# A change to a kernel

A Trainium2 kernel in Tile. Each change is traced through the code before it is run; then its result is given, and at the end why.

## The inputs

From the reference program:

~~~python
D_MODEL = 1024
BATCH = 1
SEQ = 256
DEPTH = 2
CTX_LEN = 256
GRID_W = 64
N_HEADS = 8
QK_NOPE_DIM = 128
QK_ROPE_DIM = 64
V_HEAD_DIM = 128
Q_LORA_RANK = 256
KV_LORA_RANK = 256
ROPE_BASE = 10000.0
Q_BLOCK = 128
MLA_SCALE = (QK_NOPE_DIM + QK_ROPE_DIM) ** -0.5
MLA_WIDTH = N_HEADS * V_HEAD_DIM
S5_WIDTH = 1024
S5_GROUP = 16
S5_GROUPS = S5_WIDTH // S5_GROUP
S5_STATE = 64
DT_MIN = 1e-3
DT_MAX = 1e-1
D_FF = 2816
FFN_RESIDUAL_WEIGHT = 0.5
N_ADA = 9
EPS = 1e-6
IN_SPLITS = (Q_LORA_RANK, KV_LORA_RANK, QK_ROPE_DIM, S5_WIDTH, D_MODEL)
IN_COLS = Q_LORA_RANK + KV_LORA_RANK + QK_ROPE_DIM + S5_WIDTH + 2 * D_MODEL
kernel_name = "hybrid_mla_s5_macaron_dit"
~~~

The reference program's inputs, by name, type and shape:

~~~text
x: float32 [1, 256, 1024]
c: float32 [1, 1024]
ctx: float32 [1, 256, 1024]
c_ctx: float32 [1024]
ada_w: float32 [2, 1024, 9216]
ada_b: float32 [2, 9216]
norm_pre: float32 [2, 3, 1024]
norm_post: float32 [2, 3, 1024]
ffn_w_gate: float32 [2, 2, 1024, 2816]
ffn_w_up: float32 [2, 2, 1024, 2816]
ffn_w_down: float32 [2, 2, 2816, 1024]
w_in: float32 [2, 1024, 3648]
q_norm: float32 [2, 256]
w_uq: float32 [2, 256, 1536]
kv_norm: float32 [2, 256]
w_ukv: float32 [2, 256, 2048]
w_o_mla: float32 [2, 1024, 1024]
s5_a_re: float32 [2, 2, 64, 64]
s5_a_im: float32 [2, 2, 64, 64]
s5_log_dt: float32 [2, 2, 64]
s5_b_re: float32 [2, 2, 64, 64, 16]
s5_b_im: float32 [2, 2, 64, 64, 16]
s5_c_re: float32 [2, 2, 64, 16, 64]
s5_c_im: float32 [2, 2, 64, 16, 64]
s5_d: float32 [2, 1024]
glu_w: float32 [2, 1024, 1024]
glu_b: float32 [2, 1024]
w_o_s5: float32 [2, 1024, 1024]
w_out: float32 [2, 1024, 1024]
~~~

## The kernel

This version passes the check below. Parts that the changes do not touch are left out, as marked.

~~~python
from contextlib import ExitStack
import numpy as np
import concourse.bass as bass
import concourse.tile as tile
from concourse import mybir
F32 = mybir.dt.float32
F32R = mybir.dt.float32r
I32 = mybir.dt.int32
AF = mybir.ActivationFunctionType
ALU = mybir.AluOpType
PSUM = bass.MemoryType.PSUM
DRAM = bass.MemoryType.DRAM
L = 2
# ... lines 14 to 25 stand in the diff
    return bass.AP(tensor=a.tensor, offset=a.offset + extra, ap=[list(a.ap[0])] + [list(d) for d in dims])
def _f(t):
    return t.bitcast(F32)
# ... lines 29 to 35 left out
        lead = segs[i][:1] if i < len(segs) - 1 else segs[i]
# ... lines 37 to 41 left out
class Trunk:
    def __init__(self, tc, ctx, io):
# ... lines 44 to 50 left out
        self.wp = pool("weights")
# ... lines 52 to 58 stand in the diff
        self.n += 1
        return f"{p}{self.n}"
# ... lines 61 to 68 stand in the diff
        return self.pp.tile([128, 512], F32, name=self.name("acc"), tag="acc", bufs=3)
    def aux(self):
# ... lines 71 to 78 stand in the diff
            while f[0] <= self.now:
                try:
                    d = next(f[2])
                except StopIteration:
                    self.fillers.remove(f)
                    break
# ... lines 85 to 140 stand in the diff
        nc.tensor.matmul(out, hi, rl, start=False, stop=False, skip_group_check=shared)
        nc.tensor.matmul(out, lo, rh, start=False, stop=stop, skip_group_check=shared)
# ... lines 143 to 145 left out
    def split(self, src, n=512, hi=None, lo=None, scale=None):
        hi = self.blk(n, F32R, "hi") if hi is None else hi
        lo = self.blk(n, F32R, "lo") if lo is None else lo
        self.nc.scalar.activation(hi, src, AF.Copy)
        self.nc.vector.tensor_tensor(lo, src, _f(hi), op=ALU.subtract)
        return hi, lo
    def part(self, t, h):
        if t.shape[-1] == 256:
            return t.rearrange("p (s k) -> p s k", s=8)
# ... lines 155 to 170 stand in the diff
        nc.vector.tensor_tensor(w, y, y, op=ALU.mult)
        nc.vector.tensor_tensor(w, w, v, op=ALU.mult)
# ... lines 173 to 203 stand in the diff
        tiles = {}
        nxt = 0
        def load(upto):
# ... lines 207 to 213 stand in the diff
                nxt += 1
        tail = []
        def finish(l, m, h, row):
            tp = self.aux()[:, 0:128]
            nc.tensor.transpose(tp, row, self.ident)
            c = m * 8 + h * 4
            nc.vector.tensor_tensor(_ap(self.mods[l], c * 2, [[2, 4], [1, 2]]), _ap(tp, 0, [[32, 4], [1, 2]]),
                                    _ap(self.adab, l * 72 + c, [[1, 4], [0, 2]]), op=ALU.add)
# ... lines 222 to 231 stand in the diff
                                 w[:, j * 128:(j + 1) * 128], start=False, stop=False, skip_group_check=True)
# ... lines 233 to 239 stand in the diff
        yield
# ... lines 241 to 244 left out
        while not all(self.have.get((l, m)) for m in (3 * s, 3 * s + 1)):
            next(self.ada)
        A = self.const([128, 16], name="cA")
# ... lines 248 to 253 left out
    def make_gcoef(self, l, s, weight):
# ... lines 255 to 257 left out
        G = self.const([128, 16], name="cG")
        g = self.npost[:, (l * 3 + s) * 8:(l * 3 + s) * 8 + 8].unsqueeze(2).to_broadcast([128, 8, 2])
        v = self.modv(l, 3 * s + 2).rearrange("p (b r) -> p b r", r=2)
        o = G.rearrange("p (b r) -> p b r", r=2)
# ... lines 262 to 275 stand in the diff
                for j in range(LEAD):
                    if len(ws) == j:
                        ws.append(self.wget())
# ... lines 279 to 285 stand in the diff
        for _ in range(n):
            if next(self.ada, 0) == 0:
                return
# ... lines 289 to 291 left out
        nc.vector.tensor_tensor(sg, sg, pu, op=ALU.mult)
        nc.scalar.activation(out[0], sg, AF.Copy)
        nc.vector.tensor_tensor(out[1], sg, _f(out[0]), op=ALU.subtract)
    def ffn(self, l, f, xonly, nrm, nxt):
# ... lines 296 to 302 left out
        def evac(h, j, bank):
            if j not in g:
# ... lines 305 to 316 stand in the diff
                pg, pu_ = self.acc()[:, 0:n], self.acc()[:, 0:n]
# ... lines 318 to 344 left out
        for h in ((1,) if xonly else (0, 1)):
            u = 0
            for ob in range(NB):
                po = self.acc()[:, 0:256]
                for k in range(len(seg)):
                    if u // 8 == len(ws):
                        ws.append(self.wget())
                    rhs = tuple(self.part(t, h) for t in g[seg[k]])
                    self.mm3(po, ws[u // 8], u % 8, rhs, k == 0, k == len(seg) - 1)
# ... lines 354 to 365 stand in the diff
        xo = last
        n = 256 if xo else 512
# ... lines 368 to 375 left out
        s5 = self.s5_run(l, xo)
# ... lines 377 to 382 left out
        def evac(hf, j, bank):
            for i in range(2):
                b = 2 * j + i
                if hf == 0:
                    ut[b] = self.blk(name="u")
# ... lines 388 to 399 stand in the diff
        for b in range(LEAD, NB):
# ... lines 401 to 407 left out
        def lora(rhs, nn, gcol, r0):
            raw = []
            for b in range(2):
                w = self.wget()
                p = self.acc()
                self.gemm(p[:, 0:nn], w, rhs)
# ... lines 414 to 431 stand in the diff
        fq = lora(hx if xo else hp, n, self.qn, 0)
# ... lines 433 to 457 left out
        self.drain(s5)
# ... lines 459 to 473 left out
        m1 = []
# ... lines 475 to 519 left out
        whole = NB if xo else 4
        for b in range(whole):
# ... lines 522 to 544 stand in the diff
        p = self.aux()[:, 0:256]
# ... lines 546 to 550 left out
    def attention(self, l, xo, cq, ckv, krh, krl):
# ... lines 552 to 573 left out
        def project_kv(g):
# ... lines 575 to 581 left out
            for tp in range(2):
                p = self.acc()
                for i in range(2):
                    t = tp * 2 + i
                    out = p[:, i * 256:(i + 1) * 256]
# ... lines 587 to 593 stand in the diff
                vv.append(self.split(p))
# ... lines 595 to 671 left out
    def cmul(self, ore, oim, are, aim, bre, bim, tmp):
        v = self.nc.vector.tensor_tensor
        v(ore, are, bre, op=ALU.mult)
        v(tmp[0], aim, bim, op=ALU.mult)
        v(ore, ore, tmp[0], op=ALU.subtract)
        v(oim, are, bim, op=ALU.mult)
        v(tmp[1], aim, bre, op=ALU.mult)
        v(oim, oim, tmp[1], op=ALU.add)
    def s5_tables(self, l):
# ... lines 681 to 691 stand in the diff
        v.tensor_tensor(x, are, ldt, op=ALU.mult)
# ... lines 693 to 703 left out
        v.tensor_scalar(tw.bitcast(I32), kf, 127.0, 8388608.0, op0=ALU.add, op1=ALU.mult)
# ... lines 705 to 728 left out
        cs, nr, ni, f1, f2, inv = kf, r, q, u, u2, s
        v.tensor_scalar(cs, omc, -1.0, 1.0, op0=ALU.mult, op1=ALU.add)
        v.tensor_tensor(nr, em, cs, op=ALU.mult)
        v.tensor_tensor(nr, nr, omc, op=ALU.subtract)
        v.tensor_tensor(ni, ex, sn, op=ALU.mult)
        v.tensor_tensor(inv, are, are, op=ALU.mult)
# ... lines 735 to 738 left out
        v.tensor_tensor(f1, nr, are, op=ALU.mult)
# ... lines 740 to 742 left out
        v.tensor_tensor(f2, ni, are, op=ALU.mult)
        v.tensor_tensor(tw, nr, aim, op=ALU.mult)
# ... lines 745 to 750 left out
        A = slice(0, 64)
        r8 = self.s5c["r8"]
# ... lines 753 to 759 stand in the diff
            pc.append(ph[:, 64 * i:64 * i + 64])
            ps.append(ph2[:, 64 * i:64 * i + 64])
            v.tensor_tensor(w, ps[i], ps[i], op=ALU.mult)
            v.tensor_scalar(pc[i + 1], w, -2.0, 1.0, op0=ALU.mult, op1=ALU.add)
# ... lines 764 to 771 stand in the diff
            for m, (a, b) in zip((1, 2, 4), cols):
                bb = [t.unsqueeze(2).to_broadcast([128, 64, m]) for t in (a, b)]
# ... lines 774 to 776 left out
        E = {}
        E["lo"] = ladder([(pc[3 + i], ps[3 + i]) for i in range(3)])
        yield
# ... lines 780 to 786 stand in the diff
# ... lines 787 to 791 left out
            for m in (1, 2, 4):
                k = min(m, 8 - i0 - m)
                bb = [t[:, :, i0 + m - 1:i0 + m].to_broadcast([128, 64, k]) for t in (Rv, Iv)]
                o = slice(i0 + m, i0 + m + k)
# ... lines 796 to 812 stand in the diff
        g1, g2 = self.s5c["g1"], self.s5c["g2"]
        v.tensor_copy(g1, f1[:, B])
# ... lines 815 to 817 left out
    def s5_build(self, l):
# ... lines 819 to 822 left out
        X, F, E = self.s5t["X"], self.s5t["F"], self.s5t["E"]
# ... lines 824 to 828 left out
        def step():
            due = []
            for q in queue:
                q[0] -= 1
                if q[0] <= 0:
                    due.append(q)
            for q in due:
# ... lines 836 to 849 stand in the diff
                                               (es, (hi[0], lo[1], hi[1], lo[0]), ALU.add, w2)):
# ... lines 851 to 858 left out
# ... lines 859 to 865 stand in the diff
# ... lines 866 to 872 left out
            if b + 1 < NB:
                nxt = load(b + 1)
# ... lines 875 to 881 stand in the diff
                    def mm(col, n, ops):
                        for i, (d, gi, rhs) in enumerate(ops):
# ... lines 884 to 890 left out
                for d in range(2):
# ... lines 892 to 904 stand in the diff
                        xs = [_ap(X[0][j], g0 * 8, [[8, 4], [1, 8], [0, 16]]) for j in range(2)]
# ... lines 906 to 918 left out
            for d in range(2):
                sgn = -1 if d == 0 else 1
                c0 = (8 * b + d) * 8 + (7 if d == 0 else 0)
                fr, fi = (_ap(t, c0, [[16, 4], [sgn, 8], [0, 16]]) for t in F)
# ... lines 923 to 929 stand in the diff
                    def tr(o=o, d=d, ri=ri, stg=stg):
# ... lines 931 to 937 stand in the diff
                    step()
                    yield
# ... lines 940 to 942 left out
    def s5_run(self, l, xo):
        nc = self.nc
        v = nc.vector.tensor_tensor
        kk = 32 if xo else 64
        k0 = 32 if xo else 0
        V = lambda t: t.rearrange("p (c j) -> p c j", j=64)
        def rev(t, off, x_only=False):
            if x_only:
# ... lines 951 to 963 stand in the diff
            kd = self.k_dram[l][b]
            for s in range(8):
                src = bass.AP(tensor=kd.tensor, offset=kd.offset + (7 - s) * 16, ap=[[240, 16], [16 * 240, 8], [1, 128]])
# ... lines 967 to 973 stand in the diff
            py = self.aux()
            for gi in range(8):
# ... lines 976 to 980 left out
                for i, (w, c, rhs) in enumerate(ops):
                    for hh in range(2):
                        nc.tensor.matmul(py[64 * hh:64 * hh + 64, gi * kk:(gi + 1) * kk],
# ... lines 984 to 990 stand in the diff
        m_next = load_m(0)
        while self.u_ready < 1:
# ... lines 993 to 996 left out
        for b in range(NB + 1):
# ... lines 998 to 1007 left out
            for a in range(4):
                for d in range(2):
                    for ri in range(2):
                        c0 = a * 256 + d * 128 + ri * 64
                        for g2 in range(2):
# ... lines 1013 to 1015 left out
                            nc.tensor.matmul(ps[64 * g2:64 * g2 + 64, c0:c0 + 64], lhs, rhs, start=True, stop=True)
            pf, tt = load_p(b)
# ... lines 1018 to 1024 stand in the diff
            yield
            v(V(t3), V(ec), si, op=ALU.mult)
# ... lines 1027 to 1029 left out
            nc.scalar.activation(V(R), _ap(self.s5c["r8"], 8 * b, [[1, 8], [0, 64]]), AF.Copy)
            if b + 1 < NB:
# ... lines 1032 to 1038 stand in the diff
            if b + 1 < NB:
# ... lines 1040 to 1046 stand in the diff
            v(t2, w2, es, op=ALU.mult)
            v(t3, w1, es, op=ALU.mult)
# ... lines 1049 to 1061 left out
        items = []
        add = lambda src, n, hold=False: items.append((src, n, hold))
# ... lines 1064 to 1085 left out
    def run(self):
# ... lines 1087 to 1092 left out
        self.misc = self.pp.tile([128, 512], F32, name="misc", tag="misc", bufs=1)
# ... lines 1094 to 1099 stand in the diff
        self.s5c = dict(r8=self.const([128, 64]), g1=self.const([128, 128]), g2=self.const([128, 128]), bz=self.const([128, 512]))
        self.ada = self.ada_gen([(l, m) for l in range(L) for m in range(9)])
        self.adab = self.const([128, 144], name="adab")
        self.ident = self.const([128, 128], name="ident")
# ... lines 1104 to 1117 left out
        bld = self.s5_build(0)
# ... lines 1119 to 1135 stand in the diff
        self.sin = ld([128, 256], io["sin"], "sin")
        self.npost = ld([128, 48], io["npost"], "npost")
        self.qn = ld([128, 4], io["qn"], "qn")
# ... lines 1139 to 1148 stand in the diff
                self.make_coef(l, 1)
                return Norm(self, (l, 0), (l, 1), y, False)
# ... lines 1151 to 1158 left out
            nrm = self.ffn(l, 0, False, nrm, to_mixer)
# ... lines 1160 to 1167 stand in the diff
        return t
class Norm:
# ... lines 1170 to 1222 stand in the diff
def _cols(v):
# ... lines 1224 to 1254 left out
    wi, wq, wkv, sq = [], [], [], []
# ... lines 1256 to 1258 left out
        wi.append(_blocks(np.concatenate([_chan(u, 1), cq, ckv, kr, kr, gm, gs], axis=1)))
# ... lines 1260 to 1262 left out
        wq.append(np.concatenate([nope, rope], axis=2))
# ... lines 1264 to 1266 left out
        wkv.append(np.concatenate([kn, vv], axis=2))
# ... lines 1268 to 1274 left out
    pa = p.reshape(L, 3, 2, 32, 2, 64).transpose(0, 4, 5, 1, 3, 2).reshape(L, 128, 3, 64)
# ... lines 1276 to 1283 left out
    b1, b2 = st(bs)
# ... lines 1285 to 1303 left out
def kernel(**inputs):
# ... lines 1305 to 1308 left out
    for k, v in layout(inputs).items():
# ... lines 1310 to 1316 stand in the diff
    return np.ascontiguousarray(y.transpose(3, 2, 0, 1).reshape(1, 256, 1024))
~~~

## The check

Each version is built for the chip and then run in the instruction-level simulator with its race detector on. The run must end, and the outputs must be finite and agree with the reference within bounds. A version can fail by a data race, a semaphore race, a deadlock, NaN or inf, wrong values, a read of memory that it has not written, or a refusal by the build. The simulator fills memory that was never written with NaN and refuses most reads of bytes that still belong to an earlier tile. Tile gives a tile its slot at its first write; tiles of one tag take their slots in the order in which the code first writes them, while other ready work may be reordered; a deadlock over slots is found when the kernel is built.

## Change 1, to the kernel above

~~~diff
--- before.py
+++ after.py
@@ -14,12 +14,13 @@
 D = 1024
 TOK = 512
 NB = 8
-FF_SEGS = (7, 6, 5, 4)
-LEAD = 6
+FF_SEGS = (5, 5, 4, 4, 4)
+LEAD = 4
+LATE_A, LATE_B = 100, 100
 SCALE = float((128 + 64) ** -0.5)
 EPS = 1e-6
-SLOT = 512
-SLOTS = 69
+TEMPS = ("sq", "bc", "pn", "po", "rs", "sg", "rp", "adr")
+SLOTS, HALVES, S5_SLOTS = 42, 12, 22
 MAGIC = 12582912.0
 def _ap(t, extra, dims):
     a = t if isinstance(t, bass.AP) else t[:]
@@ -52,7 +53,6 @@
         self.bp = pool("blocks")
         self.pp = pool("psum", space=PSUM)
         self.dp = pool("scratch", space=DRAM)
-        ctx.enter_context(tc.manual_schedule())
         self.now = 0.0
         self.fillers = []
     def name(self, p):
@@ -61,8 +61,11 @@
     def const(self, shape, dt=F32, name="c"):
         return self.cp.tile(shape, dt, name=self.name(name))
     def blk(self, n=512, dt=F32, name="b"):
-        t = self.bp.tile([128, SLOT], dt, name=self.name(name), tag="slot", bufs=SLOTS)
-        return t[:, 0:n]
+        if n <= 256 and name in TEMPS:
+            return self.bp.tile([128, 256], dt, name=self.name(name), tag="half", bufs=HALVES)[:, 0:n]
+        return self.bp.tile([128, 512], dt, name=self.name(name), tag="slot", bufs=SLOTS)[:, 0:n]
+    def sblk(self, n=512, dt=F32, name="b"):
+        return self.bp.tile([128, 512], dt, name=self.name(name), tag="s5", bufs=S5_SLOTS)[:, 0:n]
     def sm(self, n, dt=F32, tag="sm"):
         return self.bp.tile([128, n], dt, name=self.name(tag), tag=f"{tag}{n}", bufs=2 if n >= 64 else 6)
     def acc(self):
@@ -71,8 +74,15 @@
         return self.pp.tile([128, 512], F32, name=self.name("aux"), tag="aux", bufs=2)
     def wide(self):
         return self.pp.tile([128, 1024], F32, name=self.name("wide"), tag="wide", bufs=1)
-    def add_filler(self, gen, interval, delay=0.0):
-        self.fillers.append([self.now + delay, interval, gen])
+    def add_filler(self, gen, interval, delay=0.0, late=0):
+        def lowered():
+            while True:
+                with self.tc.high_priority(-late):
+                    d = next(gen, 0)
+                if d == 0:
+                    return
+                yield d
+        self.fillers.append([self.now + delay, interval, lowered() if late else gen, gen])
     def tick(self, ns):
         self.now += ns
         for f in list(self.fillers):
@@ -85,56 +95,53 @@
                 f[0] += f[1] if d is None else d
     def drain(self, gen=None):
         for f in list(self.fillers):
-            if gen is None or f[2] is gen:
+            if gen is None or f[3] is gen:
                 for _ in f[2]:
                     pass
                 self.fillers.remove(f)
-    RAW, SPL = 3, 3
-    LA_S, LA_D = 2, 5
+    RAW, SPL = 5, 4
+    LA_S, LA_D = 4, 8
     def set_stream(self, items):
-        self.items = items
-        self.i_raw = self.i_spl = self.i_get = 0
+        self.chunks = [(src[:, c:min(c + 512, n)], min(512, n - c), hold)
+                       for src, n, hold in items for c in range(0, n, 512)]
+        self.count = [-(-n // 512) for _, n, _ in items]
+        self.i_raw = self.i_spl = self.i_get = self.i_item = 0
         self.raws, self.spls = {}, {}
     def _pump(self, extra=0):
         nc = self.nc
-        tgt_s = min(self.i_get + self.LA_S + 1 + extra, len(self.items))
-        tgt_d = min(self.i_get + self.LA_D + 1 + extra, len(self.items))
+        tgt_s = min(self.i_get + self.LA_S + 2 * extra, len(self.chunks))
+        tgt_d = min(self.i_get + self.LA_D + 2 * extra, len(self.chunks))
         while self.i_spl < tgt_s or self.i_raw < tgt_d:
             if self.i_raw < tgt_d and self.i_raw < self.i_spl + self.RAW:
-                src, n, _ = self.items[self.i_raw]
-                t = self.wp.tile([128, 1024], F32, name=self.name("raw"), tag="raw", bufs=self.RAW)
+                src, n, _ = self.chunks[self.i_raw]
+                t = self.wp.tile([128, 512], F32, name=self.name("raw"), tag="raw", bufs=self.RAW)
                 nc.sync.dma_start(t[:, 0:n], src)
                 self.raws[self.i_raw] = t
                 self.i_raw += 1
             elif self.i_spl < tgt_s:
-                _, n, hold = self.items[self.i_spl]
-                r = self.raws.pop(self.i_spl)
+                _, n, hold = self.chunks[self.i_spl]
+                r = self.raws.pop(self.i_spl)[:, 0:n]
                 if hold:
-                    w = []
-                    for c in range(0, n, 512):
-                        hi, lo = self.blk(512, F32R, "whh"), self.blk(512, F32R, "whl")
-                        nc.scalar.activation(hi, r[:, c:c + 512], AF.Copy)
-                        nc.gpsimd.tensor_tensor(lo, r[:, c:c + 512], _f(hi), op=ALU.subtract)
-                        w.append((hi, lo))
+                    hi, lo = self.blk(n, F32R, "whh"), self.blk(n, F32R, "whl")
                 else:
-                    hi = self.wp.tile([128, 1024], F32R, name=self.name("whi"), tag="whi", bufs=self.SPL)
-                    lo = self.wp.tile([128, 1024], F32R, name=self.name("wlo"), tag="wlo", bufs=self.SPL)
-                    nc.scalar.activation(hi[:, 0:n], r[:, 0:n], AF.Copy)
-                    nc.vector.tensor_tensor(lo[:, 0:n], r[:, 0:n], _f(hi[:, 0:n]), op=ALU.subtract)
-                    w = (hi, lo)
-                self.spls[self.i_spl] = w
+                    hi, lo = (self.wp.tile([128, 512], F32R, name=self.name(t), tag=t, bufs=self.SPL)[:, 0:n]
+                              for t in ("whi", "wlo"))
+                nc.scalar.activation(hi, r, AF.Copy)
+                (nc.gpsimd if hold else nc.vector).tensor_tensor(lo, r, _f(hi), op=ALU.subtract)
+                self.spls[self.i_spl] = hi, lo
                 self.i_spl += 1
             else:
                 break
     def wget(self):
         self._pump()
-        w = self.spls.pop(self.i_get)
-        self.i_get += 1
+        n = self.count[self.i_item]
+        w = [self.spls.pop(self.i_get + i) for i in range(n)]
+        self.i_get += n
+        self.i_item += 1
         return w
     def mm3(self, out, w, u, rhs, start, stop, shared=False):
         nc = self.nc
-        if isinstance(w, list):
-            w, u = w[u // 4], u % 4
+        w, u = w[u // 4], u % 4
         hi, lo = w[0][:, u * 128:u * 128 + 128], w[1][:, u * 128:u * 128 + 128]
         rh, rl = rhs
         nc.tensor.matmul(out, hi, rh, start=start, stop=False, skip_group_check=shared)
@@ -155,16 +162,17 @@
         return t.rearrange("p (s h k) -> p s h k", s=8, h=2)[:, :, h, :]
     def flat(self, t):
         return t.rearrange("p (s k) -> p s k", s=8)
-    def stat(self, r, q):
+    def region(self, r, n=1):
+        return self.misc[:, 128 + 64 * r:128 + 64 * (r + n)]
+    def stat(self, r, w, q):
         for j in range(4):
-            self.nc.tensor.matmul(self.misc[32 * j:32 * j + 32, 256 + 64 * r:320 + 64 * r], self.ones,
-                                  q[:, 64 * j:64 * j + 64], start=False, stop=False, skip_group_check=True)
-    def rstd(self, r, width, nr=1):
+            self.nc.tensor.matmul(self.region(r)[32 * j:32 * j + 32], w, q[:, 64 * j:64 * j + 64],
+                                  start=False, stop=False, skip_group_check=True)
+    def rsqrt(self, v):
         nc = self.nc
-        ps = self.misc[:, 256 + 64 * r:256 + 64 * (r + nr)]
-        v, y, w, z = (self.blk(64 * nr, name="rs") for _ in range(4))
-        nc.vector.tensor_scalar(v, ps, 1.0 / width, EPS, op0=ALU.mult, op1=ALU.add)
-        nc.vector.tensor_scalar(y.bitcast(I32), v.bitcast(I32), -0.5, 1597308921.0, op0=ALU.mult, op1=ALU.add)
+        n = v.shape[-1]
+        y, w, z = (self.blk(n, name="rs") for _ in range(3))
+        nc.vector.tensor_scalar(y.bitcast(I32), v.bitcast(I32), -0.5, 1595932665.0, op0=ALU.mult, op1=ALU.add)
         nc.vector.tensor_tensor(w, y, y, op=ALU.mult)
         nc.vector.scalar_tensor_tensor(w, w, -0.703952253, v, op0=ALU.mult, op1=ALU.mult)
         nc.vector.scalar_tensor_tensor(y, w, 1.68191413, y, op0=ALU.add, op1=ALU.mult)
@@ -173,31 +181,41 @@
         nc.vector.tensor_scalar(z, w, 0.375, -1.25, op0=ALU.mult, op1=ALU.add)
         nc.vector.tensor_tensor(z, z, w, op=ALU.mult)
         nc.vector.scalar_tensor_tensor(y, z, 1.875, y, op0=ALU.add, op1=ALU.mult)
-        nc.vector.memset(ps, 0.0)
         return y
-    def spread(self, y, c=0):
-        nc = self.nc
-        p = self.aux()[:, 0:256]
+    def rstd(self, r, width, n=1):
+        v = self.blk(64 * n, name="rs")
+        self.nc.vector.tensor_scalar(v, self.region(r, n), 1.0 / width, EPS, op0=ALU.mult, op1=ALU.add)
+        return self.rsqrt(v)
+    def spread(self, p, y):
+        p = self.aux()[:, 0:256] if p is None else p
         for j in range(4):
-            nc.tensor.matmul(p[:, 64 * j:64 * j + 64], self.ident[:, 32 * j:32 * j + 1].to_broadcast([128, 128]),
-                             y[:, c:c + 64], start=True, stop=True)
+            self.nc.tensor.matmul(p[:, 64 * j:64 * j + 64], self.ident[:, 32 * j:32 * j + 1].to_broadcast([128, 128]),
+                                  y, start=True, stop=True)
+        return p
+    def spread_sb(self, y):
         bc = self.blk(256, name="bc")
-        nc.scalar.activation(bc, p, AF.Copy)
-        return bc
-    def square(self, r, src):
+        self.nc.scalar.activation(bc, self.spread(None, y), AF.Copy)
+        return self.flat(bc)
+    def squares(self, src):
         q = self.blk(256, name="sq")
         self.nc.scalar.activation(self.flat(q) if len(src.shape) == 3 else q, src, AF.Square)
-        self.stat(r, q)
-    def close(self, l, s, i, h, y, po):
-        nc = self.nc
+        return q
+    def start_norm(self, h):
+        for i in range(NB):
+            self.stat(3 * h, self.ones, self.squares(self.part(self.x[i][:], h)))
+        self.nc.vector.tensor_scalar(self.ve[h], self.region(3 * h), D * EPS, None, op0=ALU.add)
+        self.nc.vector.memset(self.region(3 * h), 0.0)
+    def close(self, l, s, i, h, po, fast):
+        G, G2 = self.gcoef[l, s]
         c = i * 2 + h
-        if po is None:
-            po = self.part(y, h)
-        else:
-            po = po if len(po.shape) == 3 else self.flat(po)
-        self.square(h, po)
-        nc.scalar.activation(self.part(y, h), po, AF.Copy, scale=self.gcoef[l, s][:, c:c + 1])
-    ADA_AHEAD = 6
+        q = self.squares(po)
+        xy = self.blk(256, name="sq")
+        e = self.nc.vector if fast else self.nc.gpsimd
+        e.tensor_tensor(self.flat(xy), self.part(self.x[i][:], h), po, op=ALU.mult)
+        self.stat(3 * h, self.ones, q)
+        self.stat(3 * h + 1, G2[:, c:c + 1].to_broadcast([128, 32]), q)
+        self.stat(3 * h + 2, G[:, c:c + 1].to_broadcast([128, 32]), xy)
+    ADA_AHEAD = 4
     def ada_gen(self, units):
         nc = self.nc
         pieces = [(l, m, h, kt) for l, m in units for h in range(2) for kt in range(8)]
@@ -207,7 +225,8 @@
             nonlocal nxt
             while nxt < min(upto, len(pieces)):
                 l, m, h, kt = pieces[nxt]
-                w = self.blk(512, name="aw")
+                w = (self.blk(512, name="aw") if nxt < 32 else
+                     self.bp.tile([128, 512], F32, name=self.name("aw"), tag="aw", bufs=self.ADA_AHEAD))
                 c = m * 1024 + h * 512
                 nc.sync.dma_start(w, self.io["ada_w"][l, kt * 128:(kt + 1) * 128, c:c + 512])
                 tiles[nxt] = w
@@ -222,10 +241,10 @@
             if h == 1:
                 self.have[l, m] = True
         for i, (l, m, h, kt) in enumerate(pieces):
-            load(i + self.ADA_AHEAD)
+            load(i + (self.ADA_AHEAD if i + self.ADA_AHEAD > 32 else 24))
             if kt == 2 and tail:
                 finish(*tail.pop())
-            c = (i // 8 % 2) * 128
+            c = 0
             w = tiles.pop(i)
             for j in range(4):
                 nc.tensor.matmul(self.misc[32 * j:32 * j + 32, c:c + 128], self.silu[:, kt, :],
@@ -233,7 +252,7 @@
             if kt == 7:
                 row = self.sm(128, tag="adr")
                 nc.scalar.activation(row, self.misc[:, c:c + 128], AF.Copy)
-                nc.vector.memset(self.misc[:, c:c + 128], 0.0)
+                nc.scalar.activation(self.misc[:, c:c + 128], self.zeros, AF.Copy)
                 tail.append((l, m, h, row))
             yield
         finish(*tail.pop())
@@ -262,14 +281,16 @@
         nc.vector.tensor_tensor(o, v, g, op=ALU.mult)
         if weight != 1.0:
             nc.vector.tensor_scalar(G, G, weight, None, op0=ALU.mult)
-        self.gcoef[l, s] = G
-    def lead(self, nrm, evac, each):
+        G2 = self.const([128, 16], name="cG2")
+        nc.vector.tensor_tensor(G2, G, G, op=ALU.mult)
+        self.gcoef[l, s] = G, G2
+    def lead(self, nrm, evac):
         ws = []
         halves = (1,) if nrm.xonly else (0, 1)
         for h in halves:
             banks = None
             for k in range(NB):
-                nrm.need(h, k + 1)
+                nrm.block(h, k)
                 if banks is None:
                     banks = [self.acc() for _ in range(LEAD // 2)]
                 rhs = tuple(self.part(t, h) for t in nrm.h[k])
@@ -279,7 +300,6 @@
                     c = j % 2 * 256
                     self.mm3(banks[j // 2][:, c:c + 256], ws[j], k, rhs, k == 0 and c == 0, k == NB - 1, True)
                 self.now += LEAD * 345
-                each(h, k)
             for j in range(LEAD // 2):
                 evac(h, j, banks[j])
     def fill_ada(self, n):
@@ -305,12 +325,7 @@
                 g[j] = self.blk(n, F32R, "hi"), self.blk(n, F32R, "lo")
             sg = self.flat(self.blk(256, name="sg"))
             self.gated(sg, self.flat(bank[:, 0:256]), self.flat(bank[:, 256:512]), [self.part(t, h) for t in g[j]])
-        def each(h, k):
-            if not xonly and h == 0:
-                nrm.step(1, 2 if k else 1)
-                if k == NB - 1:
-                    self.fill_ada(8)
-        self.lead(nrm, evac, each)
+        self.lead(nrm, evac)
         hh = nrm.h
         for kind, si, b in plan[LEAD // 2:]:
             if kind == "gu":
@@ -354,12 +369,11 @@
                     u += 1
                 yv = self.part(y[ob], h)
                 nc.vector.tensor_tensor(yv, yv, self.flat(po), op=ALU.add)
-                self.close(l, s, ob, h, y[ob], None)
+                self.close(l, s, ob, h, yv, ob > 5)
                 self.now += len(seg) * 345
                 if h == 1:
                     self._pump(ob // 2 + 1)
-                    if not xonly:
-                        out.step(0, 1 if ob == 0 else 2)
+            out.chain(h)
         return out
     def mixer(self, l, last, nrm, nxt):
         nc = self.nc
@@ -388,12 +402,7 @@
                 nc.scalar.activation(self.part(ut[b], hf), self.flat(bank[:, i * 256:i * 256 + 256]), AF.Copy)
                 if hf == 1:
                     store_u(b)
-        def each(hf, k):
-            if hf == 0:
-                nrm.step(1, 2 if k else 1)
-                if k == NB - 1:
-                    self.fill_ada(8)
-        self.lead(nrm, evac, each)
+        self.lead(nrm, evac)
         h = nrm.h
         hp = [(perm(a), perm(b)) for a, b in h]
         hx = [(xcols(a), xcols(b)) for a, b in h]
@@ -414,18 +423,19 @@
                 r = self.blk(nn, name="lr")
                 nc.scalar.activation(r, p[:, 0:nn], AF.Copy)
                 for c in range(0, nn, 256):
-                    self.square(r0 + c // 256, r[:, c:c + 256])
+                    self.stat(r0 + c // 256, self.ones, self.squares(r[:, c:c + 256]))
                 raw.append(r)
                 self.tick(8 * 1.35 * nn)
             def fin():
                 rs = self.rstd(r0, 256, nn // 256)
-                bcs = [self.spread(rs, c // 4) for c in range(0, nn, 256)]
+                nc.vector.memset(self.region(r0, nn // 256), 0.0)
+                bc = self.aux()[:, 0:nn]
+                for c in range(0, nn, 256):
+                    self.spread(bc[:, c:c + 256], rs[:, c // 4:c // 4 + 64])
                 out = []
                 for b in range(2):
-                    for i, bc in enumerate(bcs):
-                        v = raw[b][:, i * 256:i * 256 + 256]
-                        nc.vector.scalar_tensor_tensor(v, v, gcol[:, l * 2 + b:l * 2 + b + 1], bc,
-                                                       op0=ALU.mult, op1=ALU.mult)
+                    nc.vector.scalar_tensor_tensor(raw[b], raw[b], gcol[:, l * 2 + b:l * 2 + b + 1], bc,
+                                                   op0=ALU.mult, op1=ALU.mult)
                     out.append(self.split(raw[b], nn))
                 return out
             return fin
@@ -522,23 +532,29 @@
             w = self.wget()
             p = self.acc()
             self.gemm(p[:, 0:n], w, mm)
+            nc.scalar.activation(y[b], p[:, 0:n], AF.Copy)
             for hf in ((1,) if xo else (0, 1)):
-                self.close(l, 1, b, hf, y[b], self.part(p[:, 0:n], hf))
+                self.close(l, 1, b, hf, self.part(y[b], hf), xo and b > 5)
             if xo and b >= 4:
                 self._pump(b - 3)
             self.tick(8 * Un)
+        if xo:
+            out.chain(1)
+            return out
         ws = []
-        for hf in () if xo else (0, 1):
+        for hf in (0, 1):
             for b in range(whole, NB):
                 if hf == 0:
                     ws.append(self.wget())
                 p = self.acc()[:, 0:256]
                 self.gemm(p, ws[b - whole], [tuple(self.part(t, hf) for t in m) for m in mm])
-                self.close(l, 1, b, hf, y[b], p)
+                yv = self.part(y[b], hf)
+                nc.scalar.activation(yv, self.flat(p), AF.Copy)
+                self.close(l, 1, b, hf, yv, b > 5)
                 self.now += 8 * 345
                 if hf == 1:
                     self._pump(b - whole + 1)
-                    out.step(0, 3)
+            out.chain(hf)
         return out
     def rope(self, t):
         nc = self.nc
@@ -587,7 +603,7 @@
                     for kt in range(2):
                         ch, cl = ckv[kt]
                         c = slice(t * 128, (t + 1) * 128)
-                        wh, wl = (w_[:, (4 + 2 * kt) * 128:(6 + 2 * kt) * 128] for w_ in wk)
+                        wh, wl = (w_[:, 2 * kt * 128:(2 * kt + 2) * 128] for w_ in wk[1])
                         nc.tensor.matmul(out, ch[:, c], wh, start=(kt == 0), stop=False)
                         nc.tensor.matmul(out, ch[:, c], wl, start=False, stop=False)
                         nc.tensor.matmul(out, cl[:, c], wh, start=False, stop=(kt == 1))
@@ -681,11 +697,11 @@
         nc = self.nc
         v = nc.vector
         W = 192
-        prm, prm2 = self.blk(2 * W, name="prm"), self.blk(W, name="prm")
+        prm, prm2 = self.sblk(2 * W, name="prm"), self.sblk(W, name="prm")
         nc.sync.dma_start(prm, self.io["s5p"][l, :, 0:2 * W])
         nc.sync.dma_start(prm2, self.io["s5p"][l, :, 2 * W:3 * W])
         are, aim, ldt = prm[:, 0:W], prm[:, W:2 * W], prm2
-        tt = [self.blk(512, name="ta") for _ in range(8)]
+        tt = [self.sblk(512, name="ta") for _ in range(8)]
         T = [t[:, i * W:(i + 1) * W] for t in tt for i in range(2)][:15]
         x, th, kf, r, q, tw, em, ex, u, u2, s, c, sh, omc, sn = T
         nc.scalar.activation(ldt, ldt, AF.Exp)
@@ -753,7 +769,7 @@
         v.tensor_tensor(r8, ex[:, A], ex[:, A], op=ALU.mult)
         v.tensor_tensor(r8, r8, r8, op=ALU.mult)
         v.tensor_tensor(r8, r8, r8, op=ALU.mult)
-        ph, ph2 = self.blk(512, name="ph"), self.blk(512, name="ph2")
+        ph, ph2 = self.sblk(512, name="ph"), self.sblk(512, name="ph2")
         pc, ps = [cs[:, A]], [sn[:, A]]
         for i in range(8):
             w = self.sm(64, tag="phw")
@@ -764,8 +780,8 @@
             v.scalar_tensor_tensor(ps[i + 1], ps[i], 2.0, pc[i], op0=ALU.mult, op1=ALU.mult)
         yield
         def ladder(cols):
-            tc_, ts_ = self.blk(512, name="lc"), self.blk(512, name="ls")
-            w1, w2 = self.blk(512, name="w1"), self.blk(512, name="w2")
+            tc_, ts_ = self.sblk(512, name="lc"), self.sblk(512, name="ls")
+            w1, w2 = self.sblk(512, name="w1"), self.sblk(512, name="w2")
             C, S, W1, W2 = (t.rearrange("p (c j) -> p c j", j=8) for t in (tc_, ts_, w1, w2))
             v.memset(C[:, :, 0:1], 1.0)
             v.memset(S[:, :, 0:1], 0.0)
@@ -780,7 +796,7 @@
         E["hi"] = ladder([(pc[6 + i], ps[6 + i]) for i in range(3)])
         yield
         X = {}
-        tmp = [self.blk(512, name="xt") for _ in range(2)]
+        tmp = [self.sblk(512, name="xt") for _ in range(2)]
         V = lambda t: t.rearrange("p (c j) -> p c j", j=8)
         def powers(re, im, cr, ci, i0):
             Rv, Iv, W1, W2 = (V(t) for t in (re, im, tmp[0], tmp[1]))
@@ -796,17 +812,17 @@
                 self.cmul(Rv[:, :, o], Iv[:, :, o], Rv[:, :, i0:i0 + k], Iv[:, :, i0:i0 + k],
                           bb[0], bb[1], (W1[:, :, 0:k], W2[:, :, 0:k]))
         for d in range(2):
-            re, im = self.blk(512, name="xr"), self.blk(512, name="xi")
+            re, im = self.sblk(512, name="xr"), self.sblk(512, name="xi")
             c = slice(64 + 64 * d, 128 + 64 * d)
             powers(re, im, abr[:, c], abi[:, c], 0)
             v.tensor_scalar(re, re, self.sgn, None, op0=ALU.mult)
             v.tensor_scalar(im, im, -1.0, None, op0=ALU.mult)
             X[d] = (re, im)
             yield
-        re, im = self.blk(512, name="fr"), self.blk(512, name="fi")
+        re, im = self.sblk(512, name="fr"), self.sblk(512, name="fi")
         powers(re, im, abr[:, A], abi[:, A], 1)
         yield
-        fo = (self.blk(512, name="fo"), self.blk(512, name="fo"))
+        fo = (self.sblk(512, name="fo"), self.sblk(512, name="fo"))
         fb = [t[:, A].unsqueeze(2).to_broadcast([128, 64, 8]) for t in (f1, f2)]
         self.cmul(V(fo[0]), V(fo[1]), V(re), V(im), fb[0], fb[1], (V(tmp[0]), V(tmp[1])))
         B = slice(64, 192)
@@ -836,14 +852,14 @@
                 queue.remove(q)
                 q[1]()
         def load(b):
-            t = [self.blk(k, name="pa") for k in (512, 512, 256)]
+            t = [self.sblk(k, name="pa") for k in (512, 512, 256)]
             for i, k in enumerate((512, 512, 256)):
                 nc.sync.dma_start(t[i], self.io["s5b"][l, b, :, i * 512:i * 512 + k])
             return t
         VE = lambda t: t.rearrange("p (c a b) -> p c a b", a=8, b=8)
         nxt = load(0)
         for b in range(NB):
-            ec, es, w1, w2 = (self.blk(512, name="e") for _ in range(4))
+            ec, es, w1, w2 = (self.sblk(512, name="e") for _ in range(4))
             hi = [_ap(t, 64 * b, [[8, 8], [1, 8], [0, 8]]) for t in E["hi"]]
             lo = [_ap(t, 64 * b, [[8, 8], [0, 8], [1, 8]]) for t in E["lo"]]
             for o, (x1, y1, x2, y2), op, w in ((ec, (hi[0], lo[0], hi[1], lo[1]), ALU.subtract, w1),
@@ -859,7 +875,7 @@
         for b in range(NB):
             stg = self.stg[l][b]
             pa, pb, pc = nxt
-            w, w2 = self.blk(256, name="bw"), self.blk(256, name="bw")
+            w, w2 = self.sblk(256, name="bw"), self.sblk(256, name="bw")
             dst = [_ap(bz, d * 256, [[64, 4], [48, 2], [1, 16]]) for d in range(2)]
             for d in range(2):
                 gs = [t[:, d * 64 + 8 * b:d * 64 + 8 * b + 8].unsqueeze(2).to_broadcast([128, 8, 16]) for t in (g1, g2)]
@@ -875,7 +891,7 @@
             step()
             yield
             kp = self.wide()
-            c0 = self.blk(256, name="c0")
+            c0 = self.sblk(256, name="c0")
             nc.vector.tensor_scalar(c0, pa[:, 256:512], self.sgn, None, op0=ALU.mult)
             def kernels(PT, half, stg=stg, kp=kp, c0=c0):
                 for j in (2 * half, 2 * half + 1):
@@ -892,13 +908,13 @@
                     o = 2048 + d * 1024 + half * 512
                     nc.gpsimd.dma_start(stg[:, o:o + 512], PT[d])
             def kout(b=b, kp=kp):
-                kb = self.blk(240, name="kb")
+                kb = self.sblk(240, name="kb")
                 nc.scalar.activation(kb, kp[:, 0:240], AF.Copy)
                 later(1, lambda: nc.gpsimd.dma_start(self.k_dram[l][b], kb))
             for half in range(2):
                 PT = {}
                 for d in range(2):
-                    P, W = self.blk(512, name="P"), self.blk(512, name="PW")
+                    P, W = self.sblk(512, name="P"), self.sblk(512, name="PW")
                     g0 = 8 * b + 4 * half
                     cs = [_ap(t, d * 128 + 64 * half, [[16, 4], [0, 8], [1, 16]]) for t in (pa[:, 256:512], pc)]
                     if d == 0:
@@ -923,7 +939,7 @@
                 br = _ap(pa, d * 64, [[16, 4], [0, 8], [1, 16]])
                 bi = _ap(pa, 128 + d * 64, [[16, 4], [0, 8], [1, 16]])
                 for ri, (x1, y1, x2, y2, op) in enumerate(((fr, br, fi, bi, ALU.subtract), (fr, bi, fi, br, ALU.add))):
-                    o, w = self.blk(512, name="mt"), self.blk(512, name="mw")
+                    o, w = self.sblk(512, name="mt"), self.sblk(512, name="mw")
                     v(V(o), x1, y1, op=ALU.mult)
                     v(V(w), x2, y2, op=ALU.mult)
                     v(o, o, w, op=op)
@@ -931,7 +947,7 @@
                         p = self.aux()
                         for a in range(4):
                             nc.tensor.transpose(p[:, a * 128:(a + 1) * 128], o[:, a * 128:(a + 1) * 128], self.ident)
-                        m = self.blk(512, name="m1")
+                        m = self.sblk(512, name="m1")
                         nc.scalar.activation(m, p, AF.Copy)
                         later(1, lambda: nc.gpsimd.dma_start(stg[:, (d * 2 + ri) * 512:(d * 2 + ri + 1) * 512], m))
                     later(3, tr)
@@ -951,13 +967,13 @@
                 return _ap(t, off + 63, [[-1, 32]])
             return _ap(t, off + 31, [[32, 2], [-1, 32]])
         def load_m(b):
-            t = [self.blk(512, name="m1l") for _ in range(6)]
+            t = [self.sblk(512, name="m1l") for _ in range(6)]
             for i in range(6):
                 c = i * 512 if i < 4 else 2048 + i * 512
                 nc.sync.dma_start(t[i], self.stg[l][b][:, c:c + 512])
             return t
         def load_p(b):
-            t = [self.blk(512, name="pl") for _ in range(4)]
+            t = [self.sblk(512, name="pl") for _ in range(4)]
             for i in range(4):
                 nc.sync.dma_start(t[i], self.stg[l][b][:, 2048 + i * 512:2560 + i * 512])
             tt = self.bp.tile([128, 1024], F32, name=self.name("tt"), tag="tt", bufs=1)
@@ -967,7 +983,7 @@
                 nc.sync.dma_start(tt[16 * s:16 * s + 16].rearrange("p (g c) -> p g c", g=8), src)
             return t, tt
         def load_u(b):
-            uc = self.blk(512, name="uc")
+            uc = self.sblk(512, name="uc")
             nc.gpsimd.dma_start(uc, self.u_dram[l][b].rearrange("s (c g) k -> (s c) (g k)", c=16))
             return uc
         def readout(b, X, uc, pf, tt):
@@ -984,7 +1000,7 @@
                                          w[:, c + 64 * hh:c + 64 * hh + 64], rhs, start=(i == 0), stop=(i == 2))
             return py
         def store(b, py):
-            yo = self.blk(8 * kk, name="yo")
+            yo = self.sblk(8 * kk, name="yo")
             nc.scalar.activation(yo, py[:, 0:8 * kk], AF.Copy)
             dst = self.y_dram[l][b].rearrange("s (c g) k -> (s c) g k", c=16)[:, :, 0:kk]
             nc.gpsimd.dma_start(dst, yo.rearrange("p (g k) -> p g k", g=8))
@@ -1018,7 +1034,7 @@
             yield
             pv = ps.rearrange("p (c r j) -> p c r j", r=2, j=64)
             sr, si = pv[:, :, 0, :], pv[:, :, 1, :]
-            t1, t2, t3, t4 = (self.blk(512, name="t") for _ in range(4))
+            t1, t2, t3, t4 = (self.sblk(512, name="t") for _ in range(4))
             v(V(t1), V(ec), sr, op=ALU.mult)
             v(V(t2), V(es), si, op=ALU.mult)
             v(t1, t1, t2, op=ALU.add)
@@ -1032,7 +1048,7 @@
                 m_next = load_m(b + 1)
             yield
             nc.vector.memset(V(R)[:, :, 0:1], 0.0)
-            w1, w2 = (self.blk(512, name="w") for _ in range(2))
+            w1, w2 = (self.sblk(512, name="w") for _ in range(2))
             nc.vector.tensor_tensor_scan(w1, R, t1, 0.0, op0=ALU.mult, op1=ALU.add)
             nc.vector.tensor_tensor_scan(w2, R, t3, 0.0, op0=ALU.mult, op1=ALU.add)
             yield
@@ -1040,7 +1056,7 @@
                 while self.u_ready <= b + 1:
                     yield
                 u_next = load_u(b + 1)
-            X = [self.blk(512, name="X") for _ in range(2)]
+            X = [self.sblk(512, name="X") for _ in range(2)]
             for t in X:
                 nc.gpsimd.memset(V(t)[:, :, 0:1], 0.0)
             v(t1, w1, ec, op=ALU.mult)
@@ -1094,6 +1110,9 @@
         nc.vector.memset(self.misc, 0.0)
         self.ones = self.const([128, 32])
         nc.vector.memset(self.ones, 1.0)
+        self.zeros = self.const([128, 128])
+        nc.vector.memset(self.zeros, 0.0)
+        self.ve = [self.const([128, 64], name="ve") for _ in range(2)]
         self.mods = [self.const([128, 144]) for _ in range(L)]
         self.have, self.coef, self.gcoef = {}, {}, {}
         self.s5t = None
@@ -1119,17 +1138,13 @@
         for i in range(NB):
             self.fill_ada(3)
             nc.sync.dma_start(self.x[i], io["x"][i])
-            next(bld)
-            if i:
-                for h in range(2):
-                    self.square(2 + h, self.part(self.x[i - 1][:], h))
+            with self.tc.high_priority(-4000):
+                next(bld)
+        nrm = Norm(self, None, (0, 0), None, False)
         for h in range(2):
-            self.square(2 + h, self.part(self.x[NB - 1][:], h))
+            self.start_norm(h)
+            nrm.chain(h)
         self._pump(4)
-        nrm = Norm(self, None, (0, 0), None, False)
-        nrm.step(0)
-        self.fill_ada(4)
-        nrm.step(1)
         self.make_coef(0, 0)
         self.rot = ld([128, 128], io["rot"], "rot")
         self.cos = ld([128, 256], io["cos"], "cos")
@@ -1139,10 +1154,11 @@
         self.kvn = ld([128, 4], io["kvn"], "kvn")
         self.sd = ld([128, 16], io["sd"], "sd")
         self.gb = ld([128, 16], io["gb"], "gb")
-        self.add_filler(self.ada, 2600.0, 2000.0)
+        self.add_filler(self.ada, 2600.0, 2000.0, LATE_A)
         for l in range(L):
             xo = l == L - 1
-            self.add_filler(bld, 3300.0, 1000.0)
+            if l == 0:
+                self.add_filler(bld, 3300.0, 1000.0, LATE_B)
             def to_mixer(y):
                 self.drain(bld)
                 self.s5t = None
@@ -1160,8 +1176,10 @@
             nrm = self.mixer(l, xo, nrm, to_ffn2)
             if not xo:
                 bld = self.s5_build(l + 1)
+                self.add_filler(bld, 6000.0, 1000.0, LATE_B)
             nrm = self.ffn(l, 1, xo, nrm, to_next)
-        nrm.finish()
+        for i in range(NB):
+            nrm.block(1, i)
     def _ld(self, shape, src, name):
         t = self.const(shape, name=name)
         self.nc.sync.dma_start(t, src)
@@ -1170,53 +1188,49 @@
     def __init__(self, T, post, pre, y, xonly, out=None):
         self.T, self.post, self.pre, self.y, self.xonly, self.out = T, post, pre, y, xonly, out
         self.h = [None] * NB
-        self.done = {0: 0, 1: 0}
-        self.gens = {h: self.gen(h) for h in ((1,) if xonly else (0, 1))}
-    def gen(self, h):
+        self.bc = {}
+    def chain(self, h):
+        T, v = self.T, self.T.nc.vector
+        b1 = b2 = None
+        if self.post is not None:
+            r = T.rstd(3 * h, D)
+            b1 = T.spread_sb(r)
+            if self.pre is not None:
+                a = T.blk(64, name="rs")
+                v.tensor_tensor(a, r, T.region(3 * h + 1), op=ALU.mult)
+                v.scalar_tensor_tensor(a, T.region(3 * h + 2), 2.0, a, op0=ALU.mult, op1=ALU.add)
+                v.tensor_tensor(a, a, r, op=ALU.mult)
+                v.tensor_tensor(T.ve[h], T.ve[h], a, op=ALU.add)
+            v.memset(T.region(3 * h, 3), 0.0)
+        if self.pre is not None:
+            w = T.blk(64, name="rs")
+            v.tensor_scalar(w, T.ve[h], D * EPS, 1.0 / D, op0=ALU.max, op1=ALU.mult)
+            b2 = T.spread_sb(T.rsqrt(w))
+        self.bc[h] = b1, b2
+    def block(self, h, i):
         T, nc = self.T, self.T.nc
+        b1, b2 = self.bc[h]
+        xv = T.part(T.x[i][:], h)
+        c = i * 2 + h
         if self.post is not None:
-            bc = T.flat(T.spread(T.rstd(h, D)))
-            yield
-            for i in range(NB):
-                t = T.blk(256, name="po")
-                xv = T.part(T.x[i][:], h)
-                nc.vector.tensor_tensor(T.flat(t), T.part(self.y[i], h), bc, op=ALU.mult)
-                add = nc.vector if i == NB - 1 else nc.gpsimd
-                add.tensor_tensor(xv, xv, T.flat(t), op=ALU.add)
-                if self.out is not None:
-                    nc.sync.dma_start(self.out[i].rearrange("p (s k) -> p s k", s=8), xv)
-                else:
-                    T.square(2 + h, xv)
-                yield
+            G = T.gcoef[self.post][0]
+            t = T.flat(T.blk(256, name="po"))
+            nc.vector.scalar_tensor_tensor(t, T.part(self.y[i], h), G[:, c:c + 1], b1, op0=ALU.mult, op1=ALU.mult)
+            (nc.vector if i < 2 else nc.gpsimd).tensor_tensor(xv, xv, t, op=ALU.add)
+        if self.out is not None:
+            nc.sync.dma_start(self.out[i].rearrange("p (s k) -> p s k", s=8), xv)
         if self.pre is None:
             return
-        bc = T.flat(T.spread(T.rstd(2 + h, D)))
-        yield
         A, B = T.coef[self.pre]
-        n = 256 if self.xonly else 512
-        for i in range(NB):
-            c = i * 2 + h
-            if self.h[i] is None:
-                self.h[i] = T.blk(n, F32R, "hhi"), T.blk(n, F32R, "hlo")
-            hi, lo = (T.part(t, h) for t in self.h[i])
-            t, w = (T.flat(T.blk(256, name="pn")) for _ in range(2))
-            nc.vector.tensor_tensor(t, T.part(T.x[i][:], h), bc, op=ALU.mult)
-            nc.scalar.activation(hi, t, AF.Identity, bias=B[:, c:c + 1], scale=A[:, c:c + 1])
-            nc.scalar.activation(w, t, AF.Identity, bias=B[:, c:c + 1], scale=A[:, c:c + 1])
-            nc.vector.tensor_tensor(lo, w, _f(hi), op=ALU.subtract)
-            self.done[h] = i + 1
-            yield
-    def step(self, h, n=1):
-        for _ in range(n):
-            if next(self.gens[h], 0) == 0:
-                return
-    def need(self, h, k):
-        while self.done[h] < k:
-            next(self.gens[h])
-    def finish(self):
-        for g in self.gens.values():
-            for _ in g:
-                pass
+        if self.h[i] is None:
+            n = 256 if self.xonly else 512
+            self.h[i] = T.blk(n, F32R, "hhi"), T.blk(n, F32R, "hlo")
+        hi, lo = (T.part(t, h) for t in self.h[i])
+        t, w = (T.flat(T.blk(256, name="pn")) for _ in range(2))
+        nc.vector.tensor_tensor(t, xv, b2, op=ALU.mult)
+        nc.scalar.activation(hi, t, AF.Identity, bias=B[:, c:c + 1], scale=A[:, c:c + 1])
+        nc.scalar.activation(w, t, AF.Identity, bias=B[:, c:c + 1], scale=A[:, c:c + 1])
+        nc.vector.tensor_tensor(lo, w, _f(hi), op=ALU.subtract)
 def build(tc, io):
     with ExitStack() as ctx:
         Trunk(tc, ctx, io).run()
@@ -1310,7 +1324,7 @@
         arrays[f"in_{k}_dram"] = v
         io[k] = nc.dram_tensor(f"in_{k}_dram", v.shape, mybir.dt.from_np(v.dtype), kind="ExternalInput").ap()
     io["out"] = nc.dram_tensor("out_0_dram", (8, 128, 256), F32, kind="ExternalOutput").ap()
-    with tile.TileContext(nc) as tc:
+    with tile.TileContext(nc, schedule_with_timeline_sim=True) as tc:
         build(tc, io)
     r = run_bass_kernel_spmd(nc, [arrays], core_ids=[0])
     y = np.asarray(r.results[0]["out_0_dram"]).reshape(8, 128, 8, 32)
~~~

### Trace

1. Hunks in order.
- Constants: `FF_SEGS` (5,5,4,4,4), `LEAD` 4; pool tags slot 42, half 12, s5 22.
- `manual_schedule` goes; `add_filler` wraps late generators in a lowered priority.
- The weight stream is cut into 512-column chunks: raw 5, whi and wlo 4 each.
- `misc` columns: ada 0..127, six 64-wide regions from 128.
- `rstd` is split into `rstd` and `rsqrt`; `spread_sb`, `squares`, `start_norm` and a three-sum `close` are new.
- ada tiles: the first 32 in slot, the rest in tag aw.
- `gcoef` becomes a pair (G, G2).
- `lead` calls `nrm.block`; the ffn and mixer ends call `out.chain`.
- `project_kv` reads `wk[1]`; S5 tiles move to tag s5.
- `zeros` and `ve` are new constants; `Norm` is rewritten; `schedule_with_timeline_sim=True` is added.

2. FFN segments. 5+5+4+4+4 = 22 = 2816/128. The lead makes `LEAD // 2` = 2 banks for 4 weights, and `plan[LEAD // 2:]` takes the rest. With acc at 3 buffers, two lead banks fit.

3. Chunk stream. An item of 1024 columns gives 2 chunks, and `wget` returns a list of (hi, lo). `mm3` takes `w[u // 4], u % 4`: u=0 reads chunk 0 column 0, u=3 column 384, u=7 chunk 1 column 384. The old slice in `project_kv` began at column 512 for kt=0 and 768 for kt=1; the new one takes 0 and 256 of chunk 1. Same bytes. First `wget`: `tgt_s` = i_get+4, so at least 2 chunks exist for the pop.

4. Can the 4 whi buffers lock? At i_get=g the pump writes up to chunk g+3, which reuses the slot of chunk g-1. The readers of g-1 were issued earlier unless the item is held, and held items live in tag slot. With `_pump(4)` at the start, the split target reaches chunk 12. Chunks 0..7 belong to the four lead weights, and later chunks 8..11 are 4 whi. No cycle there.

5. Regions. `128 + 64*(0+6)` = 512, the end of the bank. Halves use 0..2 and 3..5. The q lora uses r0=0; where the kv call puts its r0 is left out. `fin` clears its regions with memset after `rstd` reads them, before the output closes accumulate. `chain` clears all three of its half, and `start_norm` clears region 3h. ada clears its 128 columns from `self.zeros`, which is memset in `run`.

6. Is start=False onto zeros right with the written bits? The Trainium skill's PSUM page gives zero as the only seed safe in both bit states, since accumulating and overwriting agree. `misc` is memset first and no printed matmul into it starts a group.

7. The norm algebra. x' = x + G·y·r, so sum x'² = sum x² + 2r·sum(Gxy) + r²·sum(G²y²). Code: a = r·R1; a = 2·R2 + a; a = a·r; ve += a. That matches. `close` runs with x already updated by the preceding `block`, since every `h[k]` needed it. `ve` holds sum + D·EPS, and `max(ve, D*EPS)` times 1/D gives the mean plus EPS. y now stays unscaled, and `block` applies `G[:, c:c+1]`, so the gain is applied once.

8. Constant of the seed. 0x5F1FFFF9 = 1593835520 + 2097145 = 1595932665, which belongs with 0.703952253 and 1.68191. The correction step after it is kept.

9. Operand legality. `tensor_tensor(a, r, T.region(...))` has one PSUM input; so has `scalar_tensor_tensor(a, region, 2.0, a)`. The lora product reads `bc` in PSUM and `raw` in SBUF. In `close`, GpSimd reads x and `po`; each caller passes a view of y in SBUF, because the mixer first runs `activation(y[b], p...)` or `activation(yv, ...)`. GpSimd never meets PSUM.

10. `lead` with one start per bank. Column group 256 begins with start=False and needs the c=0 start ahead of it. With manual order removed, could they swap? Both write one PSUM tile on TensorE, where Tile keeps queue order for a same-bank pair. That order suffices for clears.

11. Slot tag, FFN lead, after half 0: previous y 8, h 16, held weights 16, total 40; g needs 4 more, total 44 against 42. Is this a lock? y[0] is freed by `block(1, 0)`, which comes later in code but takes only half tiles and existing h tiles. Half holds bc 4, sg up to 2, block temporaries 3, of 12. So y[0] and y[1] free before g is written, and the count settles at 42.

12. s5 tag. Tables, at `fo`: ta at most 8, E 4, xt 2, X 4, F 2, fo 2 = at most 22. S5 run, at the X allocation: t 4, w 2, ec and es 2, next m 6, pf 4, uc 2, X 2 = 22 (R taken as t2, whose naming is left out). The second meets the limit exactly, and neither passes it. In the build loop: X and F 6, pa 6, c0 1, P 4, mt and mw 4, m 1 = 22 at worst.

13. PSUM banks: acc 3, aux 2, wide 2, misc 1 = 8.

14. SBUF bytes. Old pools: 69·2048 + 3·4096 + 6·4096 + 4096 = 182272. New: 42·2048 + 12·1024 + 22·2048 + 5·2048 + 8·2048 + 4·2048 + 4096 = 86016 + 12288 + 45056 + 10240 + 16384 + 8192 + 4096 = 182272. Equal. New constants: zeros 512, ve 512, six G2 at 64 = 384, together 1408. Adding x 16384 and roughly 13.8 KB of small tiles gives about 212448 of about 212,800. Some small tiles are left out, so this closes only as an estimate.

15. ada tiles. i=0 loads 24 in slot; at i=13 the fifth aw tile waits for piece 32's reader. That reader depends on misc and silu only, and other work may pass the waiting DMA. `make_coef(0, 0)` pulls further pieces if needed.

16. Fillers. `drain(bld)` compares `f[3]`, the raw generator, and runs `f[2]`. `if l == 0` avoids a second filler, because layer 1's is added after mixer 0.

17. Initial norm. `start_norm(h)` writes `ve[h]` before `chain(h)` reads it. From the last layer's mixer output on, only half 1 is updated, and `nrm.block(1, i)` writes all 8 outputs.

18. Weighing. The algebra, layouts and tile counts close. The riskiest new access is the running `ve` update in `chain`, closed by `v.memset(T.region(3 * h, 3), 0.0)` after its reads. What stays open is a space margin of some hundred bytes and slot counts in attention, whose lines are left out. No printed line shows a fault, so the forecast is that the version passes.

Verdict before the run: it passes the check (chance of passing: 66 in 100).

### Result

The version passed the check.

## Why change 1 passed

A near version deadlocked:

~~~text
DeadlockException: Deadlock detected!
Tile aux166_719 (needed by I-720, InstMatmult from kernel.py::231) is waiting for a slot of tag 'aux' of pool 'psum' (bufs=2); all of that tag's slots are held by aux106_543, aux119_612.
Tile whi270_1314 (needed by I-1316, InstActivation from kernel.py::129) is waiting for a slot of tag 'whi' of pool 'weights' (bufs=4); all of that tag's slots are held by whi153_689, whi156_695, whi159_701, whi162_707.
Tile raw272_1318 (needed by I-1319, InstDMACopy from kernel.py::118) is waiting for a slot of tag 'raw' of pool 'weights' (bufs=5); all of that tag's slots are held by raw152_687, raw155_693, raw158_699, raw161_705, raw269_1312.
[cut]
~~~

From that version to this one:

~~~diff
--- before.py
+++ after.py
@@ -188,7 +188,13 @@
         return self.rsqrt(v)
     def spread(self, p, y):
+        p = self.aux()[:, 0:256] if p is None else p
         for j in range(4):
             self.nc.tensor.matmul(p[:, 64 * j:64 * j + 64], self.ident[:, 32 * j:32 * j + 1].to_broadcast([128, 128]),
                                   y, start=True, stop=True)
+        return p
+    def spread_sb(self, y):
+        bc = self.blk(256, name="bc")
+        self.nc.scalar.activation(bc, self.spread(None, y), AF.Copy)
+        return self.flat(bc)
     def squares(self, src):
         q = self.blk(256, name="sq")
@@ -1186,9 +1192,8 @@
     def chain(self, h):
         T, v = self.T, self.T.nc.vector
-        bc = T.aux()
-        self.bc[h] = T.flat(bc[:, 0:256]), T.flat(bc[:, 256:512])
+        b1 = b2 = None
         if self.post is not None:
             r = T.rstd(3 * h, D)
-            T.spread(bc[:, 0:256], r)
+            b1 = T.spread_sb(r)
             if self.pre is not None:
                 a = T.blk(64, name="rs")
@@ -1201,5 +1206,6 @@
             w = T.blk(64, name="rs")
             v.tensor_scalar(w, T.ve[h], D * EPS, 1.0 / D, op0=ALU.max, op1=ALU.mult)
-            T.spread(bc[:, 256:512], T.rsqrt(w))
+            b2 = T.spread_sb(T.rsqrt(w))
+        self.bc[h] = b1, b2
     def block(self, h, i):
         T, nc = self.T, self.T.nc
~~~

`chain` runs for both halves before any `block` reads what it made, and aux has two buffers. In this version `spread_sb` fills an aux tile with four matmuls, `activation(bc, self.spread(None, y), AF.Copy)` empties it, and `b1` and `b2` stay in SBUF under tag half. The aux slot is free after one short copy.

The near version stored `T.flat(bc[:, 0:256])` and its partner, views of `bc = T.aux()`, in `self.bc[h]`. Two chains then own both slots until their last `block`. The message shows both slots held and aux166_719 waiting at kernel.py::231. Counting lines through the two diffs puts that on the transpose in ada's `finish`, whose result feeds `mods`. The holders are `chain(0)` and `chain(1)` at the start: after aux106 come four `rs` names and eight `sq` names, and the next name is aux119. `make_coef(0, 0)` needs that `finish`. The blocks that would free aux need `T.coef` for `hi` and `w`. Tiles of tag half are first written in code order, so the `t` of the next block stands behind a `w` that waits for the coefficients, and the wait closes on itself. The whi and raw waits likely follow, since weights are consumed only with h. The deciding rule comes from the message and the code: a slot returns only after its last reader.

On a chip. No chip run of this version is shown, and a pass in the simulator leaves that open.

The trace in hindsight. No step decided the real risk. Step 13 counts aux as two banks and never asks how long an aux tile lives; step 18 names the `ve` update instead.
Step 15, "depends on misc and silu only", is false: reuse of misc waits for the copy into `row` (tag adr, two buffers), and a row slot is freed by the transpose into aux.
Step 14, "gives about 212448", is false as summed: 182272 + 1408 + 16384 + about 13800 is about 213864, above the limit of about 212,800.
Step 4, "up to chunk g+3", holds only for extra 0; `_pump(ob // 2 + 1)` reaches g+11.
Steps 4, 11, 12 and 14 leaned on left-out lines. The pass settles the fit and the slot doubts for the build.

To carry over. When a change keeps a PSUM tile from a small tag alive from one routine to a later one, list every other user of that tag emitted between, and check whether the last reader depends on one of them.
